# A change to a kernel

A Trainium2 kernel in raw Bass. Each change is traced through the code before it is run; then its result is given, and at the end why.

## The inputs

From the reference program:

~~~python
D_MODEL = 2048
BATCH = 1
SEQ = 256
DEPTH = 1
ATTN_HEADS = 8
HEAD_DIM = 128
ATTN_WIDTH = ATTN_HEADS * HEAD_DIM
CONV_WIDTH = D_MODEL // 2
CONV_K = 3
MOBA_BLOCK = 256
MOBA_TOP_K = 3
QUERY_CHUNK = 64
D_FF = 4 * D_MODEL
PLE_DIM = 256
RMS_EPS = 1e-6
IN_SIZES = (ATTN_WIDTH, ATTN_WIDTH, ATTN_WIDTH, CONV_WIDTH, CONV_WIDTH, CONV_WIDTH, D_MODEL, D_MODEL)
IN_COLS = sum(IN_SIZES)
N_MIXERS = 2
N_META = 16
CONV_WIDTH_2 = 31
HEAD_DIM_2 = 64
N_HEADS = D_MODEL // HEAD_DIM_2
N_KV_HEADS = N_HEADS // 8
GROUP = N_HEADS // N_KV_HEADS
WINDOW = 128
BLOCK = 128
N_BUCKETS = 32
MAX_DISTANCE = 128
D_FF_2 = ((8 * D_MODEL + 3 * 256 - 1) // (3 * 256)) * 256
QKV_WIDTH = (N_HEADS + 2 * N_KV_HEADS) * HEAD_DIM_2
LN_EPS = 1e-5
NEG_INF = -1e30
_drawn_inputs = setup_inputs
def setup_inputs(seed=0):
    out = dict(first_inputs(seed))
    for name, value in second_inputs(seed + 1).items():
        if name != "x":
            out[name + "_2"] = value
    return out
def setup_inputs(seed=0):
    import zlib
    import numpy as np
    out = dict(_drawn_inputs(seed))
    spreads = {}
    factors = {'g_q': 8.0,
     'g_k': 8.0,
     'g_ple': 8.0,
     'conv_b_in_2': 4.461,
     'conv_b_dw_2': 2.784,
     'conv_ln_g_2': 4.317,
     'conv_ln_b_2': 4.998,
     'conv_b_out_2': 3.063,
     'norm_mix_pre_2': 4.579,
     'norm_mix_post_2': 5.173,
     'norm_ffn_pre_2': 4.368,
     'norm_ffn_post_2': 6.367}
    for name, (base, spread) in spreads.items():
        noise = np.random.default_rng([zlib.crc32(name.encode()), seed]).standard_normal(out[name].shape)
        drawn = base * np.exp(spread * noise) if base else spread * noise
        out[name] = jnp.asarray(drawn.astype(out[name].dtype))
    for name, factor in factors.items():
        out[name] = (out[name] * factor).astype(out[name].dtype)
    return out
~~~

## The kernel

This version passes the check below. Parts that the changes do not touch are left out, as marked.

~~~python
from contextlib import ExitStack
import concourse.bass as bass
from concourse import mybir
F32 = mybir.dt.float32
F32R = mybir.dt.float32r
ALU = mybir.AluOpType
ACT = mybir.ActivationFunctionType
AX_X = mybir.AxisListType.X
ds = bass.ds
P = 128
D = 2048
T = 256
KT = D // P
# ... lines 14 to 16 left out
FF1 = 4 * D
PLE = 256
META = 16
TM = T + META
TAPS2 = 31
FF2 = 5632
RMS_EPS, LN_EPS = 1e-6, 1e-5
SCALE = HD ** -0.5
NEG = -1e30
RING = 4
UNIT = 1024
HPW = 256
PAD2 = TAPS2 - 1 - META
LEN2 = PAD2 + META + T
PE_TAPS = 2
PE_LAST = 21
DVE_END = TAPS2 - PE_TAPS
DVE_LAST = TAPS2 - PE_LAST
# ... lines 35 to 43 stand in the diff
             ("conv_out", 8, 2), ("w_o", 8, 4), ("ple", 8, 0.5)]
    for r in range(4):
        sizes += [(f"up{r}", 8, 4), (f"down{r}", 8, 4)]
    sizes += [("gate", 8, 4), ("conv2", 16, 4), ("out2", 8, 4)]
    for r, pairs in enumerate((8, 8, 6)):
        sizes += [(f"glu{r}", 2 * pairs, 4), (f"back{r}", 8, pairs // 2)]
    at, hp, unit = {}, 0, 0
    for name, n, per in sizes:
# ... lines 52 to 55 left out
def two_block_kernel(nc, io, out):
    at, _, UNITS = plan()
    with ExitStack() as ctx:
        def sb(name, shape, dt=F32, where=ctx):
            return where.enter_context(nc.sbuf_tensor(name, shape, dt))
        def sem(name):
            return ctx.enter_context(nc.semaphore(name))
        r = sb("r", [P, KT, T])
        A = sb("A", [P, KT, 2 * TM], F32R)
        B = sb("B", [P, KT, 2 * T], F32R)
        stage = sb("stage", [P, RING, UNIT])
        whi = sb("whi", [P, RING, UNIT], F32R)
        wlo = sb("wlo", [P, RING, UNIT], F32R)
# ... lines 69 to 74 left out
        root = sb("root", [P, 2 * T])
        rstd = sb("rstd", [P, TM])
        ident = sb("ident", [P, P])
# ... lines 78 to 84 left out
            S = sb("S", [P, 3 * P], F32, early)
# ... lines 86 to 91 left out
        gp = ctx.enter_context(nc.psum_tensor("gp", [P, 4, 512], F32))
        xp = ctx.enter_context(nc.psum_tensor("xp", [P, 4, 512], F32))
        ones = ones_r[:].bitcast(F32)
        sq_parts = B[:, KT - 2:KT, :]
# ... lines 96 to 98 left out
        def both_parts(M, kt):
            return M[:, kt, :].rearrange("p (a t) -> p a t", a=2)[:, :, 0:T]
# ... lines 101 to 123 left out
        F = area(0, KT, T)
# ... lines 125 to 130 left out
        rt = work[:, KT * T:KT * T + 2 * D].rearrange("p (a d) -> p a d", a=2)
        ot = work[:, KT * T + 2 * D:KT * T + 4 * D].rearrange("p (a d) -> p a d", a=2)
# ... lines 133 to 140 left out
        tok = small
# ... lines 142 to 144 left out
        for row, name in enumerate(["g_mix", "g_mlp", "g_ple"]):
            vec[name] = (0, 16 * row)
        vec["b_in"], vec["b_dw"], vec["ln_g"], vec["ln_b"] = (0, 48), (0, 80), (0, 96), (0, 112)
        for row, name in enumerate(["b_out", "mix_pre", "mix_post", "ffn_pre", "ffn_post"]):
# ... lines 149 to 154 left out
        def col(name, i):
            half, c = vec[name]
            return gv[:, half, ds(c + i, 1)]
        loaded = [sem(f"loaded{i}") for i in range(RING)]
        hi_ready, lo_ready, unit_used = sem("hi_ready"), sem("lo_ready"), sem("unit_used")
        cross_out, evacuated = sem("cross_out"), sem("evacuated")
# ... lines 161 to 164 left out
        early_hi, acc_folded = sem("early_hi"), sem("acc_folded")
        vec_turned, vec_ready = sem("vec_turned"), sem("vec_ready")
        acc_ready, squared = sem("acc_ready"), sem("squared")
        stat_ready, var_ready, root_ready = sem("stat_ready"), sem("var_ready"), sem("root_ready")
        inverse_ready = sem("inverse_ready")
        newton, rstd_ready = sem("newton"), sem("rstd_ready")
        r_updated, r_hi, r_ready = sem("r_updated"), sem("r_hi"), sem("r_ready")
# ... lines 172 to 191 left out
        seeded = sem("seeded")
        first_added, centre_sum, centre_ready, bias_ready = (sem("first_added"), sem("centre_sum"), sem("centre_ready"),
                                                             sem("bias_ready"))
        centred, ln_sq, ln_sq_added, ln_v_added, ln_folded = (sem("centred"), sem("ln_sq"), sem("ln_sq_added"),
                                                              sem("ln_v_added"), sem("ln_folded"))
        last_sum, mean_taken = sem("last_sum"), sem("mean_taken")
        mean_ready, ln_normed, ln_silu, ln_hi, ln_ready = (sem("mean_ready"), sem("ln_normed"), sem("ln_silu"),
# ... lines 199 to 205 stand in the diff
        token_rstd, scaled, added = sem("token_rstd"), sem("scaled"), sem("added")
        post_normed, post_sq, post_gained = sem("post_normed"), sem("post_sq"), sem("post_gained")
        first_scaled, first_sum, first_kept = sem("first_scaled"), sem("first_sum"), sem("first_kept")
        half_crossed, half_added, half_squared = sem("half_crossed"), sem("half_added"), sem("half_squared")
        glu_normed, glu_sig, glu_mul, glu_hi, glu_ready = (sem("glu_normed"), sem("glu_sig"), sem("glu_mul"),
                                                           sem("glu_hi"), sem("glu_ready"))
        out_ready, stored = sem("out_ready"), sem("stored")
# ... lines 213 to 219 left out
        def _(sp):
            def load(n, slot, src, first=False):
                if not first:
                    sp.wait_ge(lo_ready, n - RING + 1)
                dst = stage[:, slot, :].rearrange("p (k n) -> p k n", k=src.shape[1])
                sp.dma_start(dst, src).then_inc(loaded[slot], 16)
            def panel(n0, slot0, w, row0, rows, c):
                for u in range(rows // 4):
                    load(n0 + u, (slot0 + u) % RING, w[:, row0 + 4 * u:row0 + 4 * u + 4, ds(c, HPW)])
            def panels(phase, w, its, col0, first_it=0, row0=0):
                n0 = at[phase][1]
                with sp.Fori(first_it, its) as it:
                    for j in range(2):
                        panel(n0 + 8 * it + 4 * j, 0, w, row0, KT, col0 + (2 * it + j) * HPW)
            def pairs(phase, wa, ca, wb, cb, its):
                n0 = at[phase][1]
                with sp.Fori(0, its) as it:
                    panel(n0 + 8 * it, 0, wa, 0, KT, ca + it * HPW)
                    panel(n0 + 8 * it + 4, 0, wb, 0, KT, cb + it * HPW)
            def half_panels(phase, w):
                n0 = at[phase][1]
                with sp.Fori(0, 2) as it:
                    for j in range(4):
                        panel(n0 + 8 * it + 2 * j, 2 * (j % 2), w, 0, 8, (4 * it + j) * HPW)
            win = W["w_in"]
            xv = io["x"].rearrange("b (a p) d -> p (b a) d", p=P)
            for c in range(4):
                sp.dma_start(xt[:, :, 512 * c:512 * c + 512], xv[:, :, 512 * c:512 * c + 512]).then_inc(x_loaded[c], 16)
                load(c, c, win[:, 4 * c:4 * c + 4, 0:HPW], first=True)
            panel(4, 0, win, 0, KT, HPW)
# ... lines 250 to 264 left out
            with sp.Fori(0, 4) as rnd:
                with sp.Fori(0, 4) as it:
                    for j in range(2):
                        panel(at["up0"][1] + 64 * rnd + 8 * it + 4 * j, 0, W["w_up"], 0, KT,
                              rnd * D + it * (2 * HPW) + j * HPW)
                with sp.Fori(0, 4) as it:
                    for j in range(2):
                        for u in range(4):
                            load(at["down0"][1] + 64 * rnd + 8 * it + 4 * j + u, u,
                                 W["w_down"][:, ds(rnd * KT + 4 * u, 4), ds(it * (2 * HPW) + j * HPW, HPW)])
            panels("gate", W["w_ple_gate"], 4, 0)
            with sp.Fori(0, 8) as it:
                for j in range(2):
                    for u in range(4):
                        k0 = 8 * (u // 2)
                        load(at["conv2"][1] + 8 * it + 4 * j + u, u,
                             W["conv_w_in_2"][:, k0:k0 + 8, ds((2 * it + j) * P + (u % 2) * D, P)])
            panels("out2", W["conv_w_out_2"], 4, 0)
            for rnd, n in enumerate((8, 8, 6)):
                pairs(f"glu{rnd}", W["ffn_w_gate_2"], rnd * D, W["ffn_w_up_2"], rnd * D, n)
                if n == 8:
                    panels(f"back{rnd}", W["ffn_w_down_2"], 4, 0, row0=rnd * KT)
                else:
                    n0 = at["back2"][1]
                    with sp.Fori(0, 2) as it:
                        for j in range(4):
                            panel(n0 + 12 * it + 3 * j, 3 * j, W["ffn_w_down_2"], 2 * KT, 12, (4 * it + j) * HPW)
            def store(block, signal, n):
                c, t = block
                sp.wait_ge(signal, n)
                sp.dma_start(out.rearrange("b (a p) d -> p (b a) d", p=P)[:, t, 512 * c:512 * c + 512],
                             ot[:, t, 512 * c:512 * c + 512]).then_inc(stored, 16)
            store(OUT_DVE[0], added, 1)
            store(OUT_DVE[1], added, 2)
# ... lines 299 to 306 stand in the diff
        def _(pe):
            def step(hp, j, n0, M, kt0=0, units=4, slot0=0, ready=None, after=None, single=False, hi_first=False, mid=None):
                for u in range(units):
                    slot = (slot0 + u) % RING
                    pe.wait_ge(hi_ready if hi_first else lo_ready, n0 + u + 1)
                    if u == 0 and not (isinstance(hp, int) and hp == 0):
                        pe.wait_ge(evacuated, XSLOTS + hp - 1)
                    for k in range(4):
                        if mid and u in mid and k == 2:
                            mid[u]()
                        if single and u == 0 and k < 2:
                            pe.wait_ge(ready[0], ready[1] + k + 1)
                        elif ready and k % 2 == 0:
                            pe.wait_ge(ready[0], ready[1] + ready[2] * u + ready[2] // 2 * (k // 2 + 1))
                        kt = kt0 + 4 * u + k
                        first, last = u == 0 and k == 0, u == units - 1 and k == 3
                        for m in range(2):
                            c = k * HPW + m * P
                            hi, lo = whi[:, slot, c:c + P], wlo[:, slot, c:c + P]
                            bank = gp[:, 2 * j + m, :]
                            nc.tensor.matmul(bank.rearrange("p (a t) -> p a t", a=2), hi, both_parts(M, kt),
                                             start=first, stop=False)
                            if not hi_first:
                                done = nc.tensor.matmul(bank[:, T:2 * T], lo, M[:, kt, 0:T], start=False, stop=last)
                    if hi_first:
                        pe.wait_ge(lo_ready, n0 + u + 1)
                        for k in range(4):
                            for m in range(2):
                                c = k * HPW + m * P
                                done = nc.tensor.matmul(gp[:, 2 * j + m, T:2 * T], wlo[:, slot, c:c + P], M[:, kt0 + 4 * u + k, 0:T],
                                                        start=False, stop=u == units - 1 and k == 3)
                    done.then_inc(unit_used, 1)
                    if after and u in after:
                        for f in after[u]:
                            f()
            def body(phase, it, M, ready, hooks=None, kt0=0, single=False, hi_first=False, mid=None):
                hp0, n0 = at[phase]
                for j in range(2):
                    after = {u - 4 * j: f for u, f in (hooks or {}).items() if u // 4 == j}
                    step(hp0 + 2 * it + j, j, n0 + 8 * it + 4 * j, M, kt0, ready=ready, after=after,
                         single=single and j == 0, hi_first=hi_first, mid=mid if j == 0 else None)
            def column_sums(k):
                pe.wait_ge(acc_ready, 9 * (k + 1))
                nc.tensor.matmul(xp[:, 0, 0:T], ones, acc[:, 0:T], start=True, stop=False)
                nc.tensor.matmul(xp[:, 0, 0:T], ones, acc[:, T:2 * T], start=False, stop=True).then_inc(stat_ready, 1)
            sums_of = ones_r[:, 0:1].bitcast(F32)
            def token_sums(bank, column, srcs):
                for t in range(2):
                    for i, src in enumerate(srcs):
                        c = column(t)
                        done = nc.tensor.matmul(xp[:, bank, c:c + 1], src[:, t * P:t * P + P], sums_of,
                                                start=(i == 0), stop=(i == len(srcs) - 1))
                return done
            def spread(n, o):
                for t in range(2):
                    pe.wait_ge(diag_made, 2 * n + t + 1)
                    done = nc.tensor.matmul(o[:, t * P:t * P + P], ones, token_diag[:, t * P:t * P + P], start=True, stop=True)
                done.then_inc(rstd_spread, 1)
# ... lines 365 to 370 left out
            nc.tensor.transpose(xp[:, 1, 0:KT], first_gain, ident[0:KT, 0:KT]).then_inc(vec_turned, 1)
            def turn_x(c):
# ... lines 373 to 375 left out
                if c == 3:
                    pe.wait_ge(h1_ready, 4)
                    pe.wait_ge(evacuated, 1)
                for kk in range(4):
                    for t in range(2):
                        kt = 4 * c + kk
                        done = nc.tensor.transpose(x_home(c)[:, kk, t * P:t * P + P], xt[:, t, kt * P:kt * P + P], ident[:])
                    if kk % 2:
                        done.then_inc(x_turned, 1)
# ... lines 385 to 438 left out
            for k in range(KT):
                done = nc.tensor.transpose(xp[:, 3, k * TAPS2:(k + 1) * TAPS2], taps_raw[:, k * P:k * P + P],
# ... lines 441 to 463 left out
            for k in range(KT):
                done = nc.tensor.transpose(xp[:, 2, k * META:(k + 1) * META], meta_raw[:, k * P:k * P + P],
# ... lines 466 to 473 left out
            for u in range(4):
                pe.wait_ge(lo_ready, n0 + u + 1)
                for j in range(2):
# ... lines 477 to 481 left out
                    for m in range(2):
                        o = gp[:, pair % 4, m * T:m * T + T]
                        for k in range(2):
# ... lines 485 to 487 left out
                            done = nc.tensor.matmul(o, wlo[:, u, c:c + P], pT[:, k, 0:T], start=False, stop=(k == 1))
# ... lines 489 to 501 left out
            def conv2(i, j, after=None):
                hp0, n0 = at["conv2"]
                for u in range(4):
                    pe.wait_ge(lo_ready, n0 + 4 * i + u + 1)
                    if u == 0:
                        pe.wait_ge(evacuated, XSLOTS + hp0 + i - 1)
                    o = gp[:, 2 * j + u % 2, 0:TM]
                    for k in range(8):
                        kt = 8 * (u // 2) + k
                        first, last = kt == 0, kt == KT - 1
                        if u % 2 == 0:
                            pe.wait_ge(r_ready, 32 + kt + 1)
# ... lines 514 to 516 left out
                        done = nc.tensor.matmul(o, lo, A[:, kt, 0:TM], start=False, stop=last)
                    done.then_inc(unit_used, 1)
                    for f in (after or {}).get(u, ()):
                        f()
            def taps(i, half, free=True, seed=True):
                def f():
                    pe.wait_ge(evacuated, XSLOTS + at["conv2"][0] + i + 1)
# ... lines 524 to 528 left out
                    for a in range(PE_TAPS):
                        t = DVE_END + a
                        done = nc.tensor.matmul(xp[:, 2 + half, 0:T], diag[:, PE_TAPS * half + a, :],
                                                cin2[:, ds(i, 1), t:t + T].rearrange("p k t -> p (k t)"),
                                                start=(a == 0), stop=(a == PE_TAPS - 1))
                    done.then_inc(pe_tapped, 1)
# ... lines 535 to 549 left out
            keep_busy(9, gp[:, 1, :])
            pe.wait_ge(evacuated, XSLOTS + at["conv2"][0] + 16)
            pe.wait_ge(diag_last_ready, PE_LAST)
            pe.wait_ge(v_ready, 14)
            for a in range(PE_LAST):
                t = DVE_LAST + a
                done = nc.tensor.matmul(xp[:, 3, 0:T], diag_last[:, a, :], cin2[:, KT - 1, t:t + T],
                                        start=(a == 0), stop=(a == PE_LAST - 1))
            done.then_inc(pe_tapped, 1)
# ... lines 559 to 566 left out
            token_sums(2, lambda t: 4 + 2 * t + 1, [cross[:, 1, :]]).then_inc(stat_ready, 1)
# ... lines 568 to 574 left out
            pe.wait_ge(half_squared, 1)
            token_sums(0, lambda t: 3 * t + 1, [root[:, 0:T]])
            pe.wait_ge(last_sq, 1)
            token_sums(0, lambda t: 3 * t + 2, [root[:, T:2 * T]]).then_inc(stat_ready, 1)
            spread(1, post_rstd)
            body("glu0", 0, A, (r_ready, 48, 4), {3: [lambda: pe.wait_ge(first_kept, 2)]}, single=True)
            body("glu0", 1, A, (r_ready, 48, 4), {1: [lambda: column_sums(5)]})
            with pe.Fori(2, 8) as it:
                body("glu0", it, A, (r_ready, 48, 4))
            with pe.Fori(0, 4) as it:
                body("back0", it, B, (glu_ready, 0, 2))
            with pe.Fori(0, 8) as it:
                body("glu1", it, A, (r_ready, 48, 4))
            with pe.Fori(0, 4) as it:
# ... lines 589 to 637 stand in the diff
                act.wait_ge(loaded[slot], 16 * q + 16)
                if not isinstance(n, int) or n >= RING:
                    act.wait_ge(unit_used, n - RING + 1)
                nc.scalar.activation(whi[:, slot, :], stage[:, slot, :], ACT.Copy).then_inc(hi_ready, 1)
            def convert(n0, q0, units=4, slot0=0):
                for u in range(units):
                    if not isinstance(n0, int) or n0 + u + RING < UNITS:
                        take_hi(n0 + u + RING, q0 + 1 + (slot0 + u) // RING, (slot0 + u) % RING)
            def take_cross(hp, j, units_done, waited=None, bias=None):
                act.wait_ge(*(waited or (unit_used, units_done)))
                act.wait_ge(evacuated, XSLOTS + hp)
                if bias is None:
                    nc.scalar.activation(cross[:], gp[:, 2 * j:2 * j + 2, T:2 * T], ACT.Copy).then_inc(cross_out, 1)
                else:
                    for m in range(2):
                        last = nc.scalar.activation(cross[:, m, :], gp[:, 2 * j + m, T:2 * T], ACT.Identity, bias=bias(m))
                    last.then_inc(cross_out, 1)
# ... lines 655 to 667 left out
            def root_of(k):
                act.wait_ge(inverse_ready, k + 1)
                nc.scalar.activation(root[:, 0:T], root[:, 0:T], ACT.Sqrt).then_inc(root_ready, 1)
            def root_of_tokens(k, bank):
                act.wait_ge(inverse_ready, k + 1)
                nc.scalar.activation(tok[:, 2, :], by_token(bank)[:, 2, :], ACT.Sqrt).then_inc(root_ready, 1)
            def diagonal_of_tokens(k):
                act.wait_ge(rstd_ready, k + 1)
                for t in range(2):
                    nc.scalar.activation(token_diag[:, t * P:t * P + P], ident[:], ACT.Copy,
                                         scale=tok[:, 3, t:t + 1]).then_inc(diag_made, 1)
            def apply_gain(src, gain, k, h, done):
                if isinstance(h, int) and h == 7:
                    act.wait_ge(last_sq, done)
                else:
                    act.wait_ge(acc_ready, 9 * k + h + 2)
                for m in range(2):
                    t = src[:, ds(2 * h + m, 1), :]
                    last = nc.scalar.activation(t, t, ACT.Copy, scale=col(gain, 2 * h + m))
                last.then_inc(gained, 1)
            act.dma_start(first_gain, io["g_mix"].rearrange("o (k p) -> (o k) p", p=P)).then_inc(gain_loaded, 16)
            act.wait_ge(vec_turned, 1)
            nc.scalar.activation(gv[:, 0, 0:KT], xp[:, 1, 0:KT], ACT.Copy).then_inc(vec_ready, 1)
            act.wait_ge(vec_ready, 1)
            def hi_of_x(c, half):
                act.wait_ge(x_turned, 2 * c + half + 1)
                for kk in (2 * half, 2 * half + 1):
                    nc.scalar.activation(A[:, 4 * c + kk, 0:T], x_home(c)[:, kk, :], ACT.Copy,
                                         scale=col("g_mix", 4 * c + kk)).then_inc(x_hi, 1)
            def copy_x(c):
                act.wait_ge(h1_ready, 4 * c + 4)
                nc.scalar.activation(r[:, 4 * c:4 * c + 4, :], x_home(c), ACT.Copy).then_inc(evacuated, 1)
# ... lines 700 to 709 left out
            def norms(h):
                def roots():
# ... lines 712 to 714 left out
                    nc.scalar.activation(root[:], var[:], ACT.Ln).then_inc(qk_ln, 1)
                    act.wait_ge(qk_ln, h + 1)
                    nc.scalar.activation(root[:], root[:], ACT.Exp, scale=-0.5).then_inc(qk_root, 1)
# ... lines 718 to 803 left out
            def hi_of_r(c0, M, gain, hp, meta=0):
                act.wait_ge(r_updated, c0 + hp + 1)
                for m in range(2):
                    nc.scalar.activation(part(M, 0, 2 * hp + m, 1, meta), r[:, ds(2 * hp + m, 1), :], ACT.Copy,
                                         scale=col(gain, 2 * hp + m)).then_inc(r_hi, 1)
# ... lines 809 to 880 left out
            def diagonals(i):
                if i >= 2:
                    act.wait_ge(pe_tapped, i - 1)
                for a in range(PE_TAPS):
                    nc.scalar.activation(diag[:, PE_TAPS * (i % 2) + a, :], ident[:], ACT.Copy,
                                         scale=taps2[:, i, DVE_END + a:DVE_END + a + 1]).then_inc(diag_ready, 1)
            def last_diagonals(a, b):
                for t in range(a, b):
                    nc.scalar.activation(diag_last[:, t, :], ident[:], ACT.Copy,
                                         scale=taps2[:, KT - 1, DVE_LAST + t:DVE_LAST + t + 1]).then_inc(diag_last_ready, 1)
# ... lines 891 to 950 left out
            for kt in range(2):
                act.wait_ge(ln_normed, kt + 1)
                silu(kt, xp[:, kt, 0:T])
                act.wait_ge(ln_silu, kt + 1)
                nc.scalar.activation(part(A, 0, kt, 1), xp[:, kt, 0:T].unsqueeze(1), ACT.Copy).then_inc(ln_hi, 1)
            for c in range(1, 8):
# ... lines 957 to 962 left out
                nc.scalar.activation(part(A, 0, 2 * c, 2), ln_home(c), ACT.Copy).then_inc(ln_hi, 2)
# ... lines 964 to 984 left out
            act.wait_ge(unit_used, n + 4)
            act.wait_ge(evacuated, XSLOTS + hp0 + 7)
            for m in range(2):
                nc.scalar.activation(cross[:, m, :], gp[:, 2 + m, T:2 * T], ACT.Identity,
                                     bias=col("b_out", 14 + m)).then_inc([half_crossed, cross_out][m], 1)
            for m in range(2):
                act.wait_ge(*[(half_added, 1), (evacuated, XSLOTS + hp0 + 8)][m])
                nc.scalar.activation(root[:, m * T:m * T + T], U[:, KT - 2 + m, :],
                                     ACT.Square).then_inc([half_squared, last_sq][m], 1)
# ... lines 994 to 996 left out
            apply_gain(U, "mix_post", 4, 7, 1)
            for m in range(2):
                act.wait_ge(first_sum, m + 1)
                nc.scalar.activation(part(A, 0, m, 1), first_r[m].unsqueeze(1), ACT.Copy, scale=col("ffn_pre", m)).then_inc(r_hi, 1)
            for h in range(1, 8):
                act.wait_ge(r_updated, 48 + h)
                if h >= 4:
                    act.wait_ge(r_ready, 48 + 2 * (h - 3) + 2)
                for m in range(2):
                    nc.scalar.activation(gained_r(h)[:, m, :], r[:, 2 * h + m, :], ACT.Copy,
                                         scale=col("ffn_pre", 2 * h + m)).then_inc(post_gained, 1)
                act.wait_ge(post_gained, 2 * h)
                nc.scalar.activation(part(A, 0, 2 * h, 2), gained_r(h), ACT.Copy).then_inc(r_hi, 2)
            for m in range(2):
                nc.scalar.activation(r[:, m, :], first_r[m], ACT.Copy).then_inc(first_kept, 1)
            def post_squares(h):
                if h == 0:
                    act.wait_ge(first_kept, 2)
                nc.scalar.activation(U[:, 2 * h:2 * h + 2, :], r[:, 2 * h:2 * h + 2, :], ACT.Square).then_inc(post_sq, 1)
            def glu_sigmoid(c, gate):
                act.wait_ge(glu_normed, c + 1)
                nc.scalar.activation(root[:].rearrange("p (m t) -> p m t", m=2), gate, ACT.Sigmoid).then_inc(glu_sig, 1)
            def glu_high(c, it, gate):
                act.wait_ge(glu_mul, 2 * c + 2)
                nc.scalar.activation(B[:, ds(2 * it, 2), 0:T], gate, ACT.Copy).then_inc(glu_hi, 1)
# ... lines 1022 to 1029 left out
            glu(0, 1, units={2: [lambda: root_of(6)], 5: [lambda: glu_sigmoid(0, F[:, 0:2, :])],
                             6: [lambda: glu_high(0, 0, F[:, 0:2, :])]})
# ... lines 1032 to 1035 left out
            with act.Fori(0, 8) as it:
                glu(1, it, 8)
            with act.Fori(0, 4) as it:
                body("back1", it, none)
            with act.Fori(0, 6) as it:
                glu(2, it, 16)
            hp0, n0 = at["back2"]
            for h in range(8):
# ... lines 1044 to 1069 stand in the diff
                dve.wait_ge(hi_ready, n + 1)
                nc.vector.tensor_tensor(wlo[:, slot, :], stage[:, slot, :], whi[:, slot, :].bitcast(F32),
                                        ALU.subtract).then_inc(lo_ready, 1)
            def convert(n0, units=4, slot0=0):
                for u in range(units):
                    if not isinstance(n0, int) or n0 + u + RING < UNITS:
                        take_lo(n0 + u + RING, (slot0 + u) % RING)
            def add_up(hp, j, dst):
                dve.wait_ge(cross_out, hp + 1 - no_cross[0])
                nc.vector.tensor_tensor(dst, gp[:, 2 * j:2 * j + 2, 0:T], cross[:], ALU.add).then_inc(evacuated, 1)
                dve.wait_ge(evacuated, XSLOTS + hp + 1)
# ... lines 1081 to 1092 left out
            def variance(k, n, eps):
                dve.wait_ge(stat_ready, n + 1)
                nc.vector.tensor_scalar(var[:, 0:T], xp[:, 0, 0:T], 4.0 / D, 4.0 * eps, ALU.mult, ALU.add).then_inc(var_ready, 1)
                dve.wait_ge(var_ready, k + 1)
                nc.vector.reciprocal(root[:, 0:T], var[:, 0:T]).then_inc(inverse_ready, 1)
                dve.wait_ge(root_ready, k + 1)
                t, y, v = rstd[:, META:TM], root[:, 0:T], var[:, 0:T]
# ... lines 1100 to 1105 left out
            def token_newton_step(k, n, bank):
                w, v, inverse = (by_token(bank)[:, i, :] for i in range(3))
                y = tok[:, 2, :]
                dve.wait_ge(var_ready, k + 1)
                nc.vector.reciprocal(inverse, v).then_inc(inverse_ready, 1)
# ... lines 1111 to 1115 left out
                nc.vector.scalar_tensor_tensor(tok[:, 3, :], w, 3.0, y, ALU.add, ALU.mult).then_inc(rstd_ready, 1)
# ... lines 1117 to 1126 left out
            for kt in (2, 3):
                nc.vector.tensor_scalar(A[:, kt, 0:T], x_home(0)[:, kt, :], col("g_mix", kt), None, ALU.mult).then_inc(early_hi, 1)
            for c in range(4):
                for kk in range(4):
                    kt = 4 * c + kk
                    if kt in (2, 3):
                        dve.wait_ge(early_hi, kt - 1)
                    else:
                        dve.wait_ge(x_hi, 2 if c == 0 else 4 * c + 2 * (kk // 2))
                    nc.vector.scalar_tensor_tensor(A[:, kt, TM:TM + T], x_home(c)[:, kk, :], col("g_mix", kt),
                                                   A[:, kt, 0:T].bitcast(F32), ALU.mult, ALU.subtract).then_inc(h1_ready, 1)
# ... lines 1138 to 1146 left out
            def norms(h):
                def variances():
# ... lines 1149 to 1151 left out
                    nc.vector.tensor_scalar(var[:], xp[:, 0, :], 4.0 / HD, 4.0 * RMS_EPS, ALU.mult, ALU.add).then_inc(qk_var, 1)
                return variances
            def hat(h):
                def hats():
# ... lines 1156 to 1158 left out
                    for i, g in enumerate(("g_q", "g_k")):
                        nc.vector.scalar_tensor_tensor(qk[:, i:i + 1, :], qkv[:, i, ds(h, 1), :], col(g, 0),
                                                       root[:, i * T:(i + 1) * T].unsqueeze(1), ALU.mult, ALU.mult).then_inc(qk_hat, 1)
# ... lines 1162 to 1361 left out
            def taps(i, a, b, bank, n=DVE_END, pe_first=True):
                t0, done = first_tap(i), taps_before(i)
# ... lines 1364 to 1395 left out
            last = gp[:, 0, :]
# ... lines 1397 to 1437 left out
            for m in range(2):
                dve.wait_ge(*[(half_crossed, 1), (cross_out, hp0 + 8 - no_cross[0])][m])
                nc.vector.tensor_tensor(U[:, KT - 2 + m, :], gp[:, 2 + m, 0:T], cross[:, m, :],
                                        ALU.add).then_inc([half_added, evacuated][m], 1)
            dve.wait_ge(stat_ready, 6)
            total, v = tok[:, 0, :], by_token(1)[:, 1, :]
            nc.vector.tensor_reduce(total, xp[:, 0, 0:6].rearrange("p (t a) -> p t a", a=3), AX_X, ALU.add).then_inc(sums_folded, 1)
            dve.wait_ge(sums_folded, 2)
            nc.vector.tensor_scalar(v, total, 4.0 / D, 4.0 * RMS_EPS, ALU.mult, ALU.add).then_inc(var_ready, 1)
            token_newton_step(5, 1, 1)
            def post_scale(h):
                u = U[:, 2 * h:2 * h + 2, :]
                dve.wait_ge(gained, h + 1)
# ... lines 1451 to 1471 left out
            dve.wait_ge(lo_ready, at["glu0"][1] + RING)
# ... lines 1473 to 1477 left out
            def glu_product(c, four):
# ... lines 1479 to 1481 left out
                nc.vector.tensor_tensor(a, b, root[:].rearrange("p (m t) -> p m t", m=2), ALU.mult).then_inc(glu_mul, 1)
            def glu_low(c, it, four):
                dve.wait_ge(glu_hi, c + 1)
                nc.vector.tensor_tensor(B[:, ds(2 * it, 2), T:2 * T], four[:, 0:2, :], B[:, ds(2 * it, 2), 0:T].bitcast(F32),
                                        ALU.subtract).then_inc(glu_ready, 1)
            def glu(rnd, it, hp_done=0, units=None):
                def tail(hp, it, j):
                    c = hp_done + it
                    if j == 0 and not (isinstance(it, int) and c == 1):
                        dve.wait_ge(glu_ready, c)
# ... lines 1492 to 1499 left out
            def back_tail(first):
                def tail(hp, it, j):
                    f = F[:, ds(4 * it + 2 * j, 2), :]
                    if first:
                        add_up(hp, j, f)
                    else:
                        t = s[:, j, :, 0:T]
                        add_up(hp, j, t)
                        nc.vector.tensor_tensor(f, f, t, ALU.add).then_inc(r_updated, 1)
                return tail
            first = F[:, 0:4, :]
            body("glu0", 0, lambda hp, it, j: add_up(hp, j, first[:, 2 * j:2 * j + 2, :]))
            glu(0, 1, units={2: [lambda: variance(6, 6, RMS_EPS)], 4: [lambda: glu_scale(0, first)],
# ... lines 1513 to 1517 left out
            with dve.Fori(0, 8) as it:
                glu(1, it, 8)
            with dve.Fori(0, 4) as it:
                body("back1", it, back_tail(False))
            with dve.Fori(0, 6) as it:
                glu(2, it, 16)
            hp0, n0 = at["back2"]
# ... lines 1525 to 1559 stand in the diff
            nc.gpsimd.memset(mask[:], 0.0).then_inc(consts0, 1)
            nc.gpsimd.memset(three[:], 3.0)
            nc.gpsimd.memset(sq[:, 0:P], 1.0).then_inc(consts, 1)
            pool.wait_ge(consts, 1)
            nc.gpsimd.tensor_copy(ones_r[:], sq[:, 0:P]).then_inc(consts, 1)
            pool.wait_ge(consts0, 1)
            nc.gpsimd.affine_select(out=ident[:], in_=ident[:], compare_op=ALU.not_equal, fill=1.0, base=0,
                                    pattern=[[-1, P]], channel_multiplier=1).then_inc(consts, 1)
            pool.wait_ge(consts0, 2)
            for c in (0, 2):
                last = nc.gpsimd.affine_select(out=mask[:, c * P:c * P + P], in_=mask[:, c * P:c * P + P],
                                               compare_op=ALU.is_ge, fill=NEG, base=0, pattern=[[-1, P]],
                                               channel_multiplier=1)
            last.then_inc(consts, 1)
            def clear(n):
                if n:
                    pool.wait_ge(stat_ready, n)
# ... lines 1577 to 1586 left out
            for h in range(8):
                pool.wait_ge(evacuated, h // 2 + 1)
# ... lines 1589 to 1600 left out
            def refine(h):
                pool.wait_ge(qk_root, h + 1)
                nc.gpsimd.tensor_tensor(sq[:], root[:], root[:], ALU.mult).then_inc(qk_newton, 1)
# ... lines 1604 to 1608 left out
                nc.gpsimd.tensor_tensor(root[:], root[:], sq[:], ALU.mult).then_inc(qk_rstd, 1)
# ... lines 1610 to 1625 left out
            def squares_of_r(k, c0, nsq):
                clear(k)
                with pool.Fori(0, 8) as h:
                    pool.wait_ge(r_updated, c0 + h + 1)
# ... lines 1630 to 1755 left out
~~~

## The check

Each version is built for the chip and then run in the instruction-level simulator with its race detector on. The run must end, and the outputs must be finite and agree with the reference within bounds. A version can fail by a data race, a semaphore race, a deadlock, NaN or inf, wrong values, a read of memory that it has not written, or a refusal by the build. The simulator fills memory that was never written with NaN and refuses most reads of bytes that still belong to an earlier tile.

## Change 1, to the kernel above

~~~diff
--- before.py
+++ after.py
@@ -35,9 +35,9 @@
 REST = 15
 CENTRE_TILES = 4
 FIRST_CENTRED = 14
-OUT_POOL = ((1, 1), (2, 1))
-OUT_DVE = ((0, 0), (1, 0), (2, 0), (3, 0), (3, 1), (0, 1))
-TURNED = OUT_POOL + OUT_DVE
+OUT_POOL = ((0, 0), (2, 1))
+OUT_DVE = ((1, 0), (2, 0), (3, 0), (3, 1), (0, 1), (1, 1))
+TURNED = ((0, 0), (1, 0), (2, 0), (3, 0), (2, 1), (3, 1), (0, 1), (1, 1))
 XSLOTS = 4
 def plan():
     sizes = [("qkv", 12, 4), ("ga", 8, 4), ("ccx", 8, 4), ("cb", 4, 4), ("gc", 8, 4), ("attn_out", 8, 2),
@@ -199,7 +199,8 @@
                                                            sem("ln_hi"), sem("ln_ready"))
         last_sq, gained = sem("last_sq"), sem("gained")
         r_turned, rt_copied, rt_rest, f_turned = sem("r_turned"), sem("rt_copied"), sem("rt_rest"), sem("f_turned")
-        last_added = sem("last_added")
+        last_added, half_done, half_ready, last_gained = (sem("last_added"), sem("half_done"), sem("half_ready"),
+                                                          sem("last_gained"))
         token_var, token_inverse, token_root, token_newton = sem("token_var"), sem("token_inverse"), sem("token_root"), sem("token_newton")
         sums_folded, mean_sq_taken, diag_made, rstd_spread = (sem("sums_folded"), sem("mean_sq_taken"), sem("diag_made"),
                                                              sem("rstd_spread"))
@@ -299,8 +300,8 @@
             store(OUT_POOL[0], out_ready, 1)
             store(OUT_DVE[2], added, 3)
             store(OUT_DVE[3], added, 4)
+            store(OUT_DVE[4], added, 5)
             store(OUT_POOL[1], out_ready, 2)
-            store(OUT_DVE[4], added, 5)
             store(OUT_DVE[5], added, 6)
             sp.wait_ge(stored, 16 * 8)
         @block.tensor
@@ -589,49 +590,74 @@
                 body("back1", it, B, (glu_ready, 8, 2))
             with pe.Fori(0, 6) as it:
                 body("glu2", it, A, (r_ready, 48, 4))
-            def turn_r(t):
-                for kt in range(KT):
-                    done = nc.tensor.transpose(xp[:, kt // 4, (kt % 4) * P:(kt % 4) * P + P], r[:, kt, t * P:t * P + P], ident[:])
-                    if kt % 8 == 7:
-                        done.then_inc(r_turned, 1)
+            def turn_r(t, o, tiles_of):
+                for c in tiles_of:
+                    for k in range(4):
+                        done = nc.tensor.transpose(o[:, c, k * P:k * P + P], r[:, 4 * c + k, t * P:t * P + P], ident[:])
+                done.then_inc(r_turned, 1)
             pe.wait_ge(var_ready, 7)
-            turn_r(0)
+            turn_r(0, xp, range(4))
             hp0, n0 = at["back2"]
-            with pe.Fori(0, 2) as it:
-                for j in range(4):
-                    step(hp0 + 4 * it + j, j % 2, n0 + 12 * it + 3 * j, B, 0, 3, 3 * j, (glu_ready, 16, 2))
-            pe.wait_ge(rt_copied, 1)
-            turn_r(1)
-            def turn_f(t, c):
-                for kt in range(4 * c, 4 * c + 4):
-                    k = kt % 4
-                    done = nc.tensor.transpose((gp if t else xp)[:, c, k * P:k * P + P], F[:, kt, t * P:t * P + P], ident[:])
-                done.then_inc(f_turned, 1)
-            pe.wait_ge(evacuated, XSLOTS + hp0 + 7)
-            pe.wait_ge(acc_folded, 1)
-            for t in range(2):
+            for h in range(7):
+                step(hp0 + h, h % 2, n0 + 3 * h, B, 0, 3, 3 * h, (glu_ready, 16, 2))
+            def last_panel(t, after=None):
+                a = t * P
+                for u in range(3):
+                    slot = (21 + u) % RING
+                    pe.wait_ge(lo_ready, n0 + 21 + u + 1)
+                    if t == 0 and u == 0:
+                        pe.wait_ge(evacuated, XSLOTS + hp0 + 6)
+                    for k in range(4):
+                        kt = 4 * u + k
+                        for m in range(2):
+                            c = k * HPW + m * P
+                            bank = gp[:, 2 + m, :]
+                            nc.tensor.matmul(bank.rearrange("p (a t) -> p a t", a=2)[:, :, a:a + P], whi[:, slot, c:c + P],
+                                             both_parts(B, kt)[:, :, a:a + P], start=kt == 0, stop=False)
+                            done = nc.tensor.matmul(bank[:, T + a:T + a + P], wlo[:, slot, c:c + P], B[:, kt, a:a + P],
+                                                    start=False, stop=kt == 11)
+                    if t:
+                        done.then_inc(unit_used, 1)
+                    if after and u in after:
+                        after[u]()
+                if t == 0:
+                    done.then_inc(half_done, 1)
+            def half_sums(t):
+                if t == 0:
+                    pe.wait_ge(evacuated, XSLOTS + hp0 + 7)
+                    pe.wait_ge(acc_folded, 1)
                 nc.tensor.matmul(gp[:, 0, 2 * t:2 * t + 1], acc[:, t * P:t * P + P], sums_of, start=True, stop=True)
-            pe.wait_ge(half_squared, 2)
-            pe.wait_ge(last_sq, 2)
-            for t in range(2):
+                pe.wait_ge(last_sq, t + 2)
                 for m in range(2):
                     done = nc.tensor.matmul(gp[:, 0, 2 * t + 1:2 * t + 2], root[:, m * T + t * P:m * T + t * P + P], sums_of,
                                             start=(m == 0), stop=(m == 1))
-            done.then_inc(stat_ready, 1)
+                done.then_inc(stat_ready, 1)
+            def turn_f(t, c):
+                for k in range(4):
+                    done = nc.tensor.transpose(xp[:, c, k * P:k * P + P], F[:, 4 * c + k, t * P:t * P + P], ident[:])
+                done.then_inc(f_turned, 1)
+            last_panel(0)
+            last_panel(1, {1: lambda: half_sums(0)})
+            pe.wait_ge(rt_copied, 1)
             pe.wait_ge(gained, 14)
+            for c in range(3):
+                turn_f(0, c)
+            half_sums(1)
+            pe.wait_ge(gained, 15)
+            pe.wait_ge(last_gained, 1)
+            turn_f(0, 3)
+            pe.wait_ge(half_ready, 2)
+            turn_r(1, gp, (2, 3))
+            pe.wait_ge(token_var, 3)
+            turn_r(1, gp, (1, 0))
+            pe.wait_ge(added, 2)
+            turn_f(1, 2)
+            pe.wait_ge(added, 3)
+            pe.wait_ge(last_gained, 2)
+            turn_f(1, 3)
+            pe.wait_ge(scaled, 1)
+            turn_f(1, 0)
             turn_f(1, 1)
-            turn_f(1, 2)
-            pe.wait_ge(rt_copied, 2)
-            turn_f(0, 0)
-            turn_f(0, 1)
-            pe.wait_ge(rt_rest, 1)
-            turn_f(0, 2)
-            pe.wait_ge(gained, 16)
-            turn_f(0, 3)
-            pe.wait_ge(r_updated, 71)
-            turn_f(1, 3)
-            pe.wait_ge(token_var, 1)
-            turn_f(1, 0)
         @block.scalar
         def _(act):
             def take_hi(n, q, slot):
@@ -1044,26 +1070,45 @@
                 convert(n0 + 3 * h, n0 // RING, 3, 3 * h)
                 if h == 0:
                     take_cross(hp0, 0, n0 + 3)
-                    act.wait_ge(r_turned, 2)
+                    act.wait_ge(r_turned, 1)
                     nc.scalar.activation(rt[:, 0, :], xp[:].rearrange("p b f -> p (b f)"), ACT.Copy).then_inc(rt_copied, 1)
                 elif h < 7:
                     take_cross(hp0 + h, h % 2, n0 + 3 * h + 3)
                     apply_gain(F, "ffn_post", 6, h - 1, 2)
             nc.scalar.activation(table_ahead[:, 0:1], ones_r[:, 0:1].bitcast(F32), ACT.Sqrt)
+            def half_of(x, t):
+                return x.rearrange("p (m t) -> p m t", m=2)[:, :, t * P:t * P + P]
+            def last_square(t):
+                act.wait_ge(half_ready, t + 1)
+                nc.scalar.activation(half_of(root[:], t), F[:, KT - 2:KT, t * P:t * P + P], ACT.Square).then_inc(last_sq, 1)
+            def last_gain(t):
+                act.wait_ge(last_sq, t + 2)
+                for m in range(2):
+                    f = F[:, KT - 2 + m, t * P:t * P + P]
+                    last = nc.scalar.activation(f, f, ACT.Copy, scale=col("ffn_post", KT - 2 + m))
+                last.then_inc(last_gained, 1)
+            def token_sqrt(t):
+                act.wait_ge(token_inverse, t + 1)
+                nc.scalar.activation(tok[:, 1, t:t + 1], tok[:, 1, t:t + 1], ACT.Sqrt).then_inc(token_root, 1)
+            def scaled_block(i):
+                c, t = OUT_POOL[i]
+                act.wait_ge(token_rstd, t + 1)
+                act.wait_ge(f_turned, TURNED.index((c, t)) + 1)
+                nc.scalar.activation(ot[:, t, 512 * c:512 * c + 512], xp[:, c, :], ACT.Copy,
+                                     scale=tok[:, 3, t:t + 1]).then_inc(scaled, 1)
+            last_square(0)
+            last_gain(0)
             apply_gain(F, "ffn_post", 6, 6, 2)
-            for m in range(2):
-                act.wait_ge(*[(last_added, 2), (r_updated, 71)][m])
-                nc.scalar.activation(root[:, m * T:m * T + T], F[:, KT - 2 + m, :], ACT.Square).then_inc([half_squared, last_sq][m], 1)
+            token_sqrt(0)
+            scaled_block(0)
+            last_square(1)
+            last_gain(1)
+            act.wait_ge(r_turned, 2)
+            nc.scalar.activation(rt[:, 1, D // 2:D], gp[:, 2:4, :].rearrange("p b f -> p (b f)"), ACT.Copy).then_inc(rt_copied, 1)
+            token_sqrt(1)
             act.wait_ge(r_turned, 3)
-            nc.scalar.activation(rt[:, 1, 0:D // 2], xp[:, 0:2, :].rearrange("p b f -> p (b f)"), ACT.Copy).then_inc(rt_copied, 1)
-            act.wait_ge(token_inverse, 1)
-            nc.scalar.activation(tok[:, 1, :], tok[:, 1, :], ACT.Sqrt).then_inc(token_root, 1)
-            apply_gain(F, "ffn_post", 6, 7, 2)
-            act.wait_ge(token_rstd, 1)
-            for i, (c, t) in enumerate(OUT_POOL):
-                act.wait_ge(f_turned, TURNED.index((c, t)) + 1)
-                nc.scalar.activation(ot[:, t, 512 * c:512 * c + 512], (gp if t else xp)[:, c, :], ACT.Copy,
-                                     scale=tok[:, 3, t:t + 1]).then_inc(scaled, 1)
+            nc.scalar.activation(rt[:, 1, 512:1024], gp[:, 1, :], ACT.Copy).then_inc(rt_copied, 1)
+            scaled_block(1)
         @block.vector
         def _(dve):
             def take_lo(n, slot):
@@ -1525,35 +1570,52 @@
             for h in range(7):
                 convert(n0 + 3 * h, 3, 3 * h)
                 back_tail(False)(hp0 + h, h // 2, h % 2)
-            dve.wait_ge(unit_used, n0 + 24)
-            for m in range(2):
-                f = F[:, KT - 2 + m, :]
-                nc.vector.tensor_tensor(f, gp[:, 2 + m, 0:T], f, ALU.add).then_inc(last_added, 1)
-                dve.wait_ge(last_added, 2 * m + 1)
-                nc.vector.tensor_tensor(f, gp[:, 2 + m, T:2 * T], f, ALU.add).then_inc([last_added, r_updated][m], 1)
-            dve.wait_ge(r_turned, 4)
-            nc.vector.tensor_copy(rt[:, 1, D // 2:D], xp[:, 2:4, :].rearrange("p b f -> p (b f)")).then_inc(rt_rest, 1)
-            dve.wait_ge(stat_ready, 8)
-            v, y, w = tok[:, 0, :], tok[:, 1, :], tok[:, 2, :]
-            nc.vector.tensor_reduce(w, gp[:, 0, 0:4].rearrange("p (t a) -> p t a", a=2), AX_X, ALU.add).then_inc(token_var, 1)
-            dve.wait_ge(token_var, 1)
-            nc.vector.tensor_scalar(v, w, 4.0 / D, 4.0 * RMS_EPS, ALU.mult, ALU.add).then_inc(token_var, 1)
-            dve.wait_ge(token_var, 2)
-            nc.vector.reciprocal(y, v).then_inc(token_inverse, 1)
-            dve.wait_ge(token_root, 1)
-            nc.vector.tensor_tensor(w, y, y, ALU.mult).then_inc(token_newton, 1)
-            dve.wait_ge(token_newton, 1)
-            nc.vector.scalar_tensor_tensor(w, w, -1.0, v, ALU.mult, ALU.mult).then_inc(token_newton, 1)
-            dve.wait_ge(token_newton, 2)
-            nc.vector.scalar_tensor_tensor(tok[:, 3, :], w, 3.0, y, ALU.add, ALU.mult).then_inc(token_rstd, 1)
-            dve.wait_ge(token_rstd, 1)
-            dve.wait_ge(rt_copied, 2)
-            dve.wait_ge(rt_rest, 1)
-            for c, t in OUT_DVE:
+            def last_pair(t):
+                dve.wait_ge(*[(half_done, 1), (unit_used, n0 + 24)][t])
+                f = F[:, KT - 2:KT, t * P:t * P + P]
+                nc.vector.tensor_tensor(f, gp[:, 2:4, t * P:t * P + P], f, ALU.add).then_inc(last_added, 1)
+                dve.wait_ge(last_added, t + 1)
+                nc.vector.tensor_tensor(f, gp[:, 2:4, T + t * P:T + t * P + P], f, ALU.add).then_inc(half_ready, 1)
+            v, y, w = ([tok[:, i, t:t + 1] for t in range(2)] for i in range(3))
+            def token_total(t):
+                dve.wait_ge(stat_ready, 8 + t)
+                nc.vector.tensor_reduce(w[t], gp[:, 0, 2 * t:2 * t + 2], AX_X, ALU.add).then_inc(token_var, 1)
+            def token_scale(t):
+                dve.wait_ge(token_var, 2 * t + 1)
+                nc.vector.tensor_scalar(v[t], w[t], 4.0 / D, 4.0 * RMS_EPS, ALU.mult, ALU.add).then_inc(token_var, 1)
+                dve.wait_ge(token_var, 2 * t + 2)
+                nc.vector.reciprocal(y[t], v[t]).then_inc(token_inverse, 1)
+                dve.wait_ge(token_root, t + 1)
+                nc.vector.tensor_tensor(w[t], y[t], y[t], ALU.mult).then_inc(token_newton, 1)
+                dve.wait_ge(token_newton, 2 * t + 1)
+                nc.vector.scalar_tensor_tensor(w[t], w[t], -1.0, v[t], ALU.mult, ALU.mult).then_inc(token_newton, 1)
+                dve.wait_ge(token_newton, 2 * t + 2)
+                nc.vector.scalar_tensor_tensor(tok[:, 3, t:t + 1], w[t], 3.0, y[t], ALU.add, ALU.mult).then_inc(token_rstd, 1)
+                dve.wait_ge(token_rstd, t + 1)
+            def out_block(i):
+                c, t = OUT_DVE[i]
                 o = slice(512 * c, 512 * c + 512)
                 dve.wait_ge(f_turned, TURNED.index((c, t)) + 1)
-                nc.vector.scalar_tensor_tensor(ot[:, t, o], (gp if t else xp)[:, c, :], tok[:, 3, t:t + 1], rt[:, t, o],
+                nc.vector.scalar_tensor_tensor(ot[:, t, o], xp[:, c, :], tok[:, 3, t:t + 1], rt[:, t, o],
                                                ALU.mult, ALU.add).then_inc(added, 1)
+            last_pair(0)
+            token_total(0)
+            token_scale(0)
+            last_pair(1)
+            dve.wait_ge(rt_copied, 1)
+            out_block(0)
+            out_block(1)
+            token_total(1)
+            out_block(2)
+            token_scale(1)
+            dve.wait_ge(r_turned, 3)
+            nc.vector.tensor_copy(rt[:, 1, 0:512], gp[:, 0, :]).then_inc(rt_rest, 1)
+            dve.wait_ge(rt_copied, 2)
+            out_block(3)
+            dve.wait_ge(rt_rest, 1)
+            out_block(4)
+            dve.wait_ge(rt_copied, 3)
+            out_block(5)
         @block.gpsimd
         def _(pool):
             nc.gpsimd.memset(ident[:], 0.0).then_inc(consts0, 1)
~~~

### Trace

1. The hunks, in order.
- Constants: `OUT_POOL`, `OUT_DVE` reordered; `TURNED` written out with eight entries.
- New semaphores `half_done`, `half_ready`, `last_gained`.
- SP: the stores of `OUT_DVE[4]` and `OUT_POOL[1]` swap.
- PE: `turn_r` takes a target and bank list, one increment per call; `back2` unrolled for h 0..6; panel 7 becomes `last_panel(t)`, split by token half, into `gp` banks 2 and 3; `half_sums(t)` into `gp` bank 0; `turn_f` always into `xp`; `turn_r(1, ...)` into `gp`.
- ACT: `r_turned` counts change; `last_square`, `last_gain`, `token_sqrt`, `scaled_block` per half; copies from `gp` to `rt`.
- DVE: `last_pair(t)`, `token_total`, `token_scale`, `out_block` per half; a copy of `gp[:, 0, :]` to `rt`.

2. The unrolled `back2`. The old call was `step(hp0 + 4*it + j, j % 2, n0 + 12*it + 3*j, ..., 3*j, ...)`. With h = 4·it + j the slot start 3h equals 3j modulo 4, since 12 is a multiple of 4. h=0: slots 0,1,2; h=4: 12 mod 4 = 0; h=6: slots 2,3,0, banks 0,1. `last_panel` uses (21+u) mod 4 = 1,2,3, matching the old it=1, j=3 start 9 mod 4 = 1. The SP loads agree with these slots.

3. `unit_used` count. Panels 0..6 bring it to n0+21. `last_panel(0)` adds nothing, `last_panel(1)` adds 3, giving n0+24, which `last_pair(1)` waits for. Are slots 1..3 overwritten between the two passes? `back2` is the last phase, so n0+24 = UNITS, and `convert` loads only when `n0 + u + RING < UNITS`; the last unit taken is n0+23. The weights stay for both passes.

4. Accumulation flags in `last_panel`. `start=kt == 0` on the `hi` matmul, once per bank per pass. In pass t=1 the start on bank 2+m clears the written-bits of the whole bank but, by the Trainium skill, "PSUM — Partial Sum Buffer", not the data. Group t=0 has ended by then in PE order, so its sums survive. The `lo` matmul adds onto columns the `hi` matmul has just written. The values are right.

5. Entry to `last_panel(0)`. It waits `evacuated >= XSLOTS + hp0 + 6`, the same value `step` would use for hp = hp0+7 (`XSLOTS + hp - 1`). `add_up` for hp leaves `evacuated` at `XSLOTS + hp + 1`, so this means panel 5, the last user of banks 2,3, is read out. The `glu_ready` waits are dropped, but steps h=0..6 already waited for the same values on PE. Closed by those earlier waits.

6. Banks 2 and 3 between PE and DVE. PE runs
`last_panel(0)` ending in `done.then_inc(half_done, 1)`, then at once
`last_panel(1, {1: lambda: half_sums(0)})`.
In pass t=1 the waits at u=0 are `lo_ready >= n0+22`, already met in pass 0; the `evacuated` wait is only for `t == 0`. So PE begins writing `gp[:, 2+m]` columns 128..255 and 384..511 immediately.
DVE in `last_pair(0)` waits `(half_done, 1)` and then reads
`gp[:, 2:4, t * P:t * P + P]` (columns 0..127) and `gp[:, 2:4, T + t * P:T + t * P + P]` (columns 256..383), all 128 partitions.

7. Is there any order between these reads and the pass t=1 matmuls? The first PE wait that depends on DVE's reads is `pe.wait_ge(last_sq, t + 2)` in `half_sums(0)`, through `half_ready` and `last_square(0)`. It runs after u=1. The matmuls of u=0 and u=1 of pass t=1, kt 0..7, two banks, two matmuls each, 32 in all, carry no wait on `last_added` or `half_ready`, and DVE waits for none of them. Both sides are released by the same event. The columns are disjoint, but the same skill page states that two engines on one bank and quadrant collide whether or not they touch the same bytes, and that the guard must be by bank and quadrant. A TensorE write and a VectorE read of banks 2,3 on all four quadrants are unordered: a PSUM bank conflict. The old code waited for `unit_used >= n0 + 24` before reading these banks.

8. Bank 0 in `half_sums`. `half_sums(0)` waits `evacuated >= XSLOTS+hp0+7`, so panel 6 is out of banks 0,1. `token_total(0)` reads columns 0..1 after `stat_ready >= 8`. `half_sums(1)` begins with a matmul into column 2 of bank 0 before its `last_sq` wait. Its preceding PE waits are `rt_copied 1` and `gained 14`, neither of which follows `token_total(0)`. This is a second unordered pair on one bank, later than step 7.

9. Deadlock check. PE `half_sums(0)` needs `last_sq >= 2`: one earlier increment plus `last_square(0)`, which needs `half_ready 1`, from `last_pair(0)`, which needs only `half_done`. PE `half_sums(1)` needs `last_sq 3`: ACT order is `token_sqrt(0)`, `scaled_block(0)`, `last_square(1)`. `scaled_block(0)` needs `token_rstd 1` and `f_turned >= 1`; `turn_f(0,0)` precedes `half_sums(1)`. `half_ready 2` comes from `last_pair(1)`, after `token_scale(0)` and `unit_used n0+24`. DVE `out_block(0)`, `(1)` need `f_turned` 2 and 3, issued before `half_sums(1)`. `token_total(1)` gives `token_var 3`, releasing `turn_r(1, gp, (1, 0))`. `token_scale(1)` needs `token_sqrt(1)`, after ACT's `r_turned 2`, which PE gives after `half_ready 2`. No cycle appears. The producers of `acc_folded` and `acc_ready` are left out.

10. `TURNED` against PE order: (0,0),(1,0),(2,0),(3,0),(2,1),(3,1),(0,1),(1,1) matches `turn_f(0,0..2)`, `(0,3)`, `(1,2)`, `(1,3)`, `(1,0)`, `(1,1)`. Reuse of `xp`: bank 2 after `added 2` (block (2,0)), bank 3 after `added 3`, bank 0 after `scaled 1`, bank 1 after `added 1`, implied by `added 2`. The first writes follow `rt_copied 1`.

11. `turn_r(1, ...)` into `gp`. Banks 2,3 follow `half_ready 2`; banks 1,0 follow `token_var 3`. ACT reads bank 1 and DVE bank 0 after `r_turned 3`: different banks. `rt[:, 1]` is written in three pieces, 0:512, 512:1024, 1024:2048, each awaited by its `out_block`. The GpSimd add for block (2,1) is left out, so whether it waits for `rt_copied` cannot be read.

12. `gained`: 8 earlier, six in the loop give 14, h=6 gives 15. `turn_f(0,3)` reads tiles 12..15 after `gained 15` and `last_gained 1`. The counts fit. The tile operands of ACT and DVE take one PSUM input each, fp32, which is legal.

13. Weighing. Counts, slots and flags hold and no deadlock forms. The first fault met is step 7: PE writing banks 2,3 for the second token half while DVE reads the first half from the same banks, with nothing ordering them on any schedule. Step 8 comes later and is of the same kind. The forecast is a data race by PSUM bank conflict; a pass would need the detector to judge by bytes alone.

Verdict before the run: it fails with a data race (chance of passing: 17 in 100).

### Result

The version failed with a data race.

~~~text
PsumBankConflict: PSUM bank conflict (core 0): DVE READ(gp) and the earlier PE WRITE(gp) both use PSUM bank 2, partitions 0-31, and nothing orders them: the earlier instruction is PE instruction #14858 and engine DVE is only synchronized with PE instructions through #14840.
Prior Instruction I-8981 :  PE Matmult out=[dt.float32@gp_set+1408:[[2048, 128], [1, 128]]] in=[dt.float32r@B_set+2176:[[8192, 128], [1, 128]], dt.float32r@wlo_set+2048:[[4096, 128], [1, 128]]] start_tensor_calc=False stop_tensor_calc=False tile_size=(128, 128) tile_position=(0, 0) 
Current Instruction I-16355 : DVE TensorTensor wait:S[half_done]>=1 out=[dt.float32@work_set+3584:[[12804, 128], [256, 2], [1, 128]]] in=[dt.float32@gp_set+1024:[[2048, 128], [512, 2], [1, 128]], dt.float32@work_set+3584:[[12804, 128], [256, 2], [1, 128]]] op=AluOpType.add  update:S[last_added]++1
~~~

## Trying a fix

Steps 6 and 7 found it: DVE's `half_done` read is known only through PE #14840; PE #14858, eighteen later, is pass 1's `lo` matmul (kt 4, bank 2). Pass 1 needs DVE's `half_ready`. Step 8's bank 0 slip is mended by moving the `last_sq` wait.

~~~diff
--- before.py
+++ after.py
@@ -627,6 +627,6 @@
                     pe.wait_ge(evacuated, XSLOTS + hp0 + 7)
                     pe.wait_ge(acc_folded, 1)
+                pe.wait_ge(last_sq, t + 2)
                 nc.tensor.matmul(gp[:, 0, 2 * t:2 * t + 1], acc[:, t * P:t * P + P], sums_of, start=True, stop=True)
-                pe.wait_ge(last_sq, t + 2)
                 for m in range(2):
                     done = nc.tensor.matmul(gp[:, 0, 2 * t + 1:2 * t + 2], root[:, m * T + t * P:m * T + t * P + P], sums_of,
@@ -638,4 +638,5 @@
                 done.then_inc(f_turned, 1)
             last_panel(0)
+            pe.wait_ge(half_ready, 1)
             last_panel(1, {1: lambda: half_sums(0)})
             pe.wait_ge(rt_copied, 1)
~~~

`half_ready` 1 follows both reads in `last_pair(0)`, which need only `half_done`, so no cycle forms. `last_sq` 3 descends from `last_pair(1)`, after `token_total(0)`, so bank 0 is ordered too; its producers need no later PE work. The second `half_ready` increment follows pass 1. No count changes. The remaining risk is the left-out GpSimd tail, whose waits for `scaled` must fit the new `OUT_POOL`. Chance of passing: 83 in 100.

The patched version passed the check.

The run confirms that the patched version passes; it was not run on a chip. The patch cures the fault and keeps the split, giving up the overlap of pass 1's matmuls with the two adds of `last_pair(0)`. Giving each token half its own bank was another place to mend; with both `m` groups in one bank and the `m` loop still innermost, the `start` flags would have to change. Moving `last_sq` holds the `acc` matmul longer than bank 0 needs, and no run tested that hunk alone. The forecast's remark on GpSimd rested on left-out lines.

## Why change 1 failed

The rule is in the message and in the Trainium skill, "PSUM — Partial Sum Buffer": two engines on one bank and quadrant must be ordered, even on disjoint columns. Before the change, `dve.wait_ge(unit_used, n0 + 24)` held DVE's reads until the whole panel was done.

By that page a chip can meet the fault too (not run): accesses that overlap in time end in status 1004, and colliding reads mostly return wrong data.

The trace in hindsight. Step 1's "reordered" is wrong: `(0, 0)` moved from `OUT_DVE` to `OUT_POOL` and `(1, 1)` the other way. Steps 6 and 7 decided it. The result settles the doubt in step 13: between two engines in PSUM, the detector judges by bank and quadrant, not by bytes. Step 8's conflict on bank 0 was not reached in the failing run; the patched version orders that pair as well. Step 3 (`UNITS`), step 9 (`acc_folded`, `acc_ready`), step 11 (the GpSimd add) and step 12 (the 8 earlier `gained` increments) rested on left-out lines.

To carry over. When a matmul panel is split by columns so that another engine can read the first part early, check that each part has its own PSUM bank or quadrant, or that a wait orders that read and the later matmuls, in either direction. Disjoint columns within one bank do not separate the accesses.
